# A change to a kernel

A Trainium2 kernel in raw Bass. Each change is traced through the code before it is run; then its result is given, and at the end why.

## The inputs

From the reference program:

~~~python
D_MODEL = 2048
BATCH = 1
SEQ = 256
DEPTH = 1
CTX_LEN = 256
GRID_W = 64
GLA_HEADS = 4
GLA_V_WIDTH = D_MODEL // 2
GLA_K_WIDTH = GLA_V_WIDTH // 2
GLA_HEAD_K = GLA_K_WIDTH // GLA_HEADS
GLA_HEAD_V = GLA_V_WIDTH // GLA_HEADS
GLA_GATE_RANK = 16
GLA_GATE_TEMP = 16.0
GLA_CHUNK = 64
HY_WIDTH = D_MODEL // 2
HY_EMB_DIM = 33
HY_FILTER_HIDDEN = 64
HY_N_INNER = 2
HY_FAST_DECAY = 0.3
HY_SLOW_DECAY = 1.5
HY_DECAY_TARGET = 1e-2
FFN_HIDDEN = ((8 * D_MODEL // 3 + 255) // 256) * 256
NORM_EPS = 1e-6
IN_SIZES = (GLA_K_WIDTH, GLA_K_WIDTH, GLA_V_WIDTH, GLA_GATE_RANK, GLA_GATE_RANK,
            GLA_V_WIDTH, 3 * HY_WIDTH, 2 * D_MODEL)
IN_WIDTH = sum(IN_SIZES)
IN_OFFSETS = tuple(sum(IN_SIZES[:i + 1]) for i in range(len(IN_SIZES) - 1))
CTX_COL_START = IN_SIZES[0]
CTX_COL_END = sum(IN_SIZES[:5])
kernel_name = "hybrid_gla_hyena_dit_layer"
~~~

The reference program's inputs, by name, type and shape:

~~~text
x: float32 [1, 256, 2048]
c: float32 [1, 2048]
ctx: float32 [1, 256, 2048]
c_ctx: float32 [2048]
w_ada: float32 [1, 2048, 12288]
b_ada: float32 [1, 12288]
norm_pre_mix: float32 [1, 2048]
norm_post_mix: float32 [1, 2048]
norm_pre_ffn: float32 [1, 2048]
norm_post_ffn: float32 [1, 2048]
w_in: float32 [1, 2048, 10272]
gla_wg_f: float32 [1, 16, 512]
gla_bg_f: float32 [1, 512]
gla_wg_b: float32 [1, 16, 512]
gla_bg_b: float32 [1, 512]
gla_norm: float32 [1, 256]
hy_short_w: float32 [1, 3, 3072]
hy_short_b: float32 [1, 3072]
hy_emb_w: float32 [1, 33, 64]
hy_emb_b: float32 [1, 64]
hy_mlp_w: float32 [1, 2, 64, 64]
hy_mlp_b: float32 [1, 2, 64]
hy_freq: float32 [1, 3, 64]
hy_out_w: float32 [1, 64, 2048]
hy_skip: float32 [1, 1024]
p_gla: float32 [1, 1024, 2048]
p_hy: float32 [1, 1024, 2048]
w_out: float32 [1, 2048, 2048]
ffn_gate: float32 [1, 2048, 5632]
ffn_up: float32 [1, 2048, 5632]
ffn_down: float32 [1, 5632, 2048]
~~~

## The kernel

This version passes the check below. Parts that the changes do not touch are left out, as marked.

~~~python
import math
from contextlib import ExitStack
import numpy as np
import concourse.bass as bass
from concourse import mybir
D, SEQ, CTX = 2048, 256, 256
HEADS, DK, DV, RANK = 4, 128, 256, 16
KW_, VW_ = HEADS * DK, HEADS * DV
CHUNK, TEMP = 64, 16.0
HY, EMB, HID = 1024, 33, 64
FFN = 5632
EPS = 1e-6
P = 128
KD = D // P
C_Q, C_K, C_V, C_LR = 0, KW_, 2 * KW_, 2 * KW_ + VW_
C_G = C_LR + 2 * RANK
C_ZH = C_G + VW_
C_MG = C_ZH + 3 * HY
K_ID, K_ONE, K_TRI, K_TRC, K_REL, K_FWD = 0, 128, 256, 640, 896, 1408
K_END = K_FWD + 1024
def layer(nc, x, c, ctxt, c_ctx, w_ada, b_ada, n_pre_mix, n_post_mix, n_pre_ffn, n_post_ffn, w_in,
          wg_f, bg_f, wg_b, bg_b, gla_norm, sh_w, sh_b, emb_w, emb_b, mlp_w, mlp_b, freq, out_w,
# ... lines 23 to 25 left out
    ALU, ACT = mybir.AluOpType, mybir.ActivationFunctionType
    MUL, ADD, SUB = ALU.mult, ALU.add, ALU.subtract
    es = ExitStack()
    with es:
        def sem(name):
            return es.enter_context(nc.semaphore(name))
        KB = 1024
        O_RAW, O_HI, O_LO, O_A2, O_ACC, O_GB = 0, 16 * KB, 32 * KB, 48 * KB, 56 * KB, 64 * KB
        O_HX, O_RC, O_M, O_C = 72 * KB, 104 * KB, 136 * KB, 192 * KB
        O_COL = O_C + K_END * 4
        O_EVC = O_COL + 1728
        ARENA = O_EVC + 2048
        es.enter_context(nc.sbuf_tensor("arena", [P, ARENA], u8))
        BASE = nc.sbuf_base - ARENA
        def at(name, off, shape, dt=f32):
            return nc.alloc_sbuf_tensor_at(name, shape, dt, offset=BASE + off)
# ... lines 42 to 46 left out
        grow = at("grow", O_GB, [P, D])
# ... lines 48 to 113 left out
        hx2 = at("hx2", O_HX, [P, KD, 512], f32r)
        hf = at("hf", O_M, [P, FFN // P, SEQ])
        ft = at("ft", O_M + 44 * KB, [P, 4, 512])
        hs = at("hs", O_RC + 16 * KB, [P, 4, 512], f32r)
        yo = at("yo", O_HX, [P, 2, D])
        junk2 = at("junk2", O_M, [P, 2, D])
        cp = at("cp", O_C, [P, K_END])
        col1 = at("col1", O_COL, [P, P])
        col2 = at("col2", O_COL + 512, [P, 112])
        modc = at("modc", O_COL + 960, [P, 6, KD])
        cs = at("cs", O_COL + 1344, [P, 2, KD])
        st = at("st", O_COL + 1472, [P, 40])
        pick = st[:, 36:39]
        eps = at("eps", O_COL + 1632, [P, 1])
        ident = cp[:, K_ID:K_ID + P]
        ones = cp[:, K_ONE:K_ONE + P]
# ... lines 130 to 135 left out
        G_NORM, SH_W, SH_B, SKIP, L_B, L_F = 0, 2, 74, 98, 106, 109
        ps = es.enter_context(nc.psum_tensor("ps", [P, 4096], f32))
        def bank(b, n=1):
            return ps[:, 512 * b:512 * (b + n)]
        def halves(b, part):
            return bank(b, 2).rearrange("p (t h n) -> p t h n", t=2, h=2)[:, :, part, :]
        kk_dram = nc.dram_tensor("kk_dram", [P, 4 * HY], f32, kind="Internal").ap()
        s_const = sem("s_const")
        s_vec = sem("s_vec")
        s_zero = sem("s_zero")
        s_pick = sem("s_pick")
        s_toks = sem("s_toks")
        s_win = sem("s_win")
        ada_in = [sem(f"ada_in{i}") for i in range(4)]
        ada_mm, ada_sum = sem("ada_mm"), sem("ada_sum")
        s_id, s_vec1 = sem("s_id"), sem("s_vec1")
        t_sem = {e: sem(f"start_{e}") for e in "pda"}
        m_pe, m_act, m_dve = sem("m_pe"), sem("m_act"), sem("m_dve")
        w_in_s = [sem(f"w_in{i}") for i in range(4)]
        hi_done, lo_done, mm_done = sem("hi_done"), sem("lo_done"), sem("mm_done")
        ev_act, ev_dve, gate_done = sem("ev_act"), sem("ev_dve"), sem("gate_done")
        x_sem = {e: sem(f"step_{e}") for e in "pda"}
        a2_in = [sem(f"a2_in{i}") for i in range(2)]
        a2_done = sem("a2_done")
        s_wgz, s_kks, s_kkl, s_inv = sem("s_wgz"), sem("s_kks"), sem("s_kkl"), sem("s_inv")
        s_row = [sem(f"s_row{i}") for i in range(4)]
        s_x1 = sem("s_x1")
        j_act, j_dve, j_pe = sem("j_act"), sem("j_dve"), sem("j_pe")
        j_sum, j_xn, w_sq = sem("j_sum"), sem("j_xn"), sem("w_sq")
        n_pe, n_act, n_dve = sem("n_pe"), sem("n_act"), sem("n_dve")
        f_act, f_add, f_up = sem("f_act"), sem("f_add"), sem("f_up")
        f_silu, f_dve = sem("f_silu"), sem("f_dve")
        hs_hi, hs_lo = sem("hs_hi"), sem("hs_lo")
        e_act, e_dve = sem("e_act"), sem("e_dve")
        y_done = sem("y_done")
        y_sq, y_row = sem("y_sq"), sem("y_row")
        s_out = sem("s_out")
        c_act, c_dve, c_pe = sem("c_act"), sem("c_dve"), sem("c_pe")
        GROUPS = ([("lr", 0, 4), ("kv", 0, 8), ("kv", 1, 8), ("kv", 2, 8)]
                  + [("q", i, 4) for i in range(2)] + [("g", i, 4) for i in range(4)]
                  + [("zh", i, 4) for i in (4, 5, 6, 7, 8, 9, 10, 11, 0, 1, 2, 3)]
                  + [("mg", i, 4) for i in range(16)] + [("p", i, 4) for i in range(8)]
                  + [("w", i, 16) for i in range(2)])
        UNITS = [(n, kind, i, q, q == cnt - 1) for n, (kind, i, cnt) in enumerate(GROUPS)
                 for q in range(cnt)]
        NM = len(UNITS)
        NG = FFN // 256
        NF = 8 * NG
        LAG = 3
        N_GRP = {kind: [n for n, gr in enumerate(GROUPS) if gr[0] == kind] for kind, _, _ in GROUPS}
        def last_unit(n):
            return sum(cnt for _, _, cnt in GROUPS[:n + 1]) - 1
        def banks_of(n):
            kind, i, _ = GROUPS[n]
            if kind == "lr":
                return 4
            if kind in ("kv", "p", "w"):
                return 4 * (i % 2)
            return 4 + 2 * (n % 2)
        STEPS = [("red", 0, 32, "pd"), ("decay", 1, 34, "pad"), ("ctxw", 0, 36, "pad"),
                 ("ctxs", 0, 38, "pa"), ("decay", 0, 41, "pad"), ("kstate", 0, 43, "pad"),
                 ("kturn", 0, 45, "pad")]
        for h in range(HEADS):
            STEPS += [("cum", h, 47 + 8 * h, "pad"), ("score", h, 50 + 8 * h, "pd"),
                      ("mix", h, 53 + 8 * h, "pa")]
        STEPS += [("sumsq", 0, 80, "pda"), ("onorm", 0, 82, "d"), ("onorm", 1, 84, "d"),
                  ("onorm", 2, 86, "d"), ("onorm", 3, 88, "d"), ("uturn", 0, 91, "pa"),
                  ("red", 1, 93, "pd")]
        STEPS += [("dft", i, 97 + 5 * i, "pd") for i in range(4)]
        STEPS += [("idft", 0, 118, "pd"), ("idft", 1, 122, "pd"), ("cut", 0, 128, "d"),
                  ("cut", 1, 134, "d"), ("red", 2, 153, "pd"), ("row", 0, 158, "d")]
        PLACE = {(0, 0): 0, (0, 2): 1, (1, 1): 2, (1, 2): 3, (0, 1): 4, (1, 0): 5}
        def stepno(name, i=0):
            return next(n for n, s in enumerate(STEPS) if s[:2] == (name, i))
        def steps_at(u):
            return [n for n, s in enumerate(STEPS) if s[2] == u]
        def upto(table, engine, n):
            return sum(engine in s[3] for s in table[:n + 1])
        def enter_step(eng, me, table, sems, n):
            order = table[n][3]
            k = order.index(me)
            for e in (order[:k] if k else "pda"):
                v = upto(table, e, n if k else n - 1)
                if v and (k or e != me):
                    eng.wait_ge(sems[e], v)
# ... lines 221 to 223 left out
        def a2_at(u):
            return [a for a, v in enumerate(A2_AT) if v == u]
        START = [("turn", 0, -9, "pda"), ("turn", 1, 3, "pd")]
        START += [("sine", i, 4 + 2 * i, "pda") for i in range(3)]
        START += [("filt", i, 10 + 2 * i, "pd") for i in range(2)]
        START += [("square", 0, 12, "a"), ("rows", 0, 15, "pa"), ("norm", 0, 17, "d"),
                  ("spec", 0, 18, "pa"), ("cols", 0, 21, "pd"), ("spec", 1, 22, "pa"),
                  ("rows", 1, 31, "pa"), ("cols", 1, 32, "pd")]
        def startno(name, i=0):
            return next(n for n, s in enumerate(START) if s[:2] == (name, i))
        EARLY = {0: (5, 8), 1: (9, 12)}
        def start_at(u):
            return [n for n, s in enumerate(START) if s[2] == u]
        N_ADA = 32
        ADA_PE = 1280
        def ada_done(eng, n):
            eng.wait_ge(ada_sum, 2 * n + 2)
            eng.wait_ge(ada_mm, n + 1)
        block = es.enter_context(nc.Block())
        def unit_source(u):
            n, kind, i, q, last = UNITS[u]
            w3 = w_in.rearrange("(k p) n -> p k n", p=P)
            if kind == "lr":
                return w3[:, 4 * q:4 * q + 4, C_LR:C_LR + P], 4
            if kind == "kv":
                return w3[:, 2 * q:2 * q + 2, C_K + 512 * i:C_K + 512 * (i + 1)], 2
            if kind in ("q", "g", "zh", "mg"):
                c0 = {"q": C_Q, "g": C_G, "zh": C_ZH, "mg": C_MG}[kind] + 256 * i
                return w3[:, 4 * q:4 * q + 4, c0:c0 + 256], 4
            if kind == "p":
                w = (p_gla if q < 2 else p_hy).rearrange("(k p) n -> p k n", p=P)
                return w[:, 4 * (q % 2):4 * (q % 2) + 4, 256 * i:256 * (i + 1)], 4
            return w_out.rearrange("(k p) n -> p k n", p=P)[:, q:q + 1, 1024 * i:1024 * (i + 1)], 1
        @block.sync
        def _(sp):
# ... lines 259 to 279 left out
            for uu in range(NM):
                if uu >= 4:
                    sp.wait_ge(hi_done, uu - 3)
                    sp.wait_ge(lo_done, uu - 3)
                srcw, kt_n = unit_source(uu)
                width = srcw.shape[1] * srcw.shape[2]
# ... lines 286 to 298 left out
            with sp.Fori(0, NG // 2) as it:
                for j in range(16):
                    w3 = (gate3, up3)[j // 4 % 2]
                    sp.wait_ge(hi_done, it * 16 + (NM + j - 3))
                    sp.wait_ge(lo_done, it * 16 + (NM + j - 3))
                    sp.dma_start(raw[:, j % 4, :].rearrange("p (k n) -> p k n", k=4),
                                 w3[:, 4 * (j % 4):4 * (j % 4) + 4,
                                    bass.ds(it * 512 + 256 * (j // 8), 256)]
                                 ).then_inc(w_in_s[j % 4], 16)
            with sp.Fori(0, FFN // P // 4) as it:
                for j in range(8):
                    sp.wait_ge(hi_done, it * 8 + (NM + NF + j - 3))
                    sp.wait_ge(lo_done, it * 8 + (NM + NF + j - 3))
                    sp.dma_start(raw[:, j % 4, :],
                                 w_down[bass.ds(it * 512 + P * (j // 2), P),
                                        1024 * (j % 2):1024 * (j % 2) + 1024]
                                 ).then_inc(w_in_s[j % 4], 16)
            for t in range(2):
                for hh in range(2):
                    sp.wait_ge(e_dve, 1 + 2 * t + hh)
                    sp.dma_start(out[P * t:P * (t + 1), 1024 * hh:1024 * (hh + 1)],
                                 yo[:, t, 1024 * hh:1024 * (hh + 1)]).then_inc(s_out, 16)
            sp.wait_ge(s_out, 64)
        @block.gpsimd
        def _(pool):
            pool.dma_start(outw[:], out_w).then_inc(s_win, 16)
            pool.dma_start(win[:], k_win.rearrange("(t p) n -> p t n", p=P)).then_inc(s_win, 16)
            pool.wait_ge(s_zero, 3)
            for dst, srcw in ((wgz[0:RANK, 0:KW_], wg_f), (wgz[RANK:2 * RANK, KW_:2 * KW_], wg_b),
                              (wgz[32:33, 0:KW_], bg_f), (wgz[32:33, KW_:2 * KW_], bg_b)):
                pool.dma_start(dst, srcw).then_inc(s_wgz, 16)
            pool.wait_ge(t_sem["a"], upto(START, "a", startno("spec", 1)))
            pool.dma_start(kk_dram, kk[:].rearrange("p a b n -> p (a b n)")).then_inc(s_kks, 16)
            for e in "pda":
                pool.wait_ge(x_sem[e], upto(STEPS, e, stepno("onorm", 3)))
            pool.wait_ge(s_kks, 16)
            pool.dma_start(kk2[:].rearrange("p a b n -> p (a b n)"), kk_dram).then_inc(s_kkl, 16)
            pool.dma_start(inv[:], k_inv.rearrange("k p n -> p k n")).then_inc(s_inv, 16)
            pool.wait_ge(x_sem["d"], upto(STEPS, "d", stepno("dft", 3)))
            pool.dma_start(grow[:], b_ada[:, 2 * D:3 * D].broadcast_to([P, D])).then_inc(s_row[0], 16)
            pool.wait_ge(x_sem["p"], upto(STEPS, "p", stepno("red", 2)))
            pool.dma_start(acc[:], n_post_mix.broadcast_to([P, D])).then_inc(s_row[1], 16)
            pool.wait_ge(ev_dve, N_GRP["w"][0])
            pool.dma_start(x1[:], x.rearrange("(t p) n -> p t n", p=P)).then_inc(s_x1, 16)
            pool.wait_ge(j_dve, 4)
            pool.dma_start(grow[:], b_ada[:, 5 * D:6 * D].broadcast_to([P, D])).then_inc(s_row[2], 16)
            pool.wait_ge(j_pe, 1)
            pool.dma_start(acc[:], n_post_ffn.broadcast_to([P, D])).then_inc(s_row[3], 16)
        @block.scalar
        def _(act):
            mine = [0]
            def link(ins):
                mine[0] += 1
                ins.then_inc(c_act, 1)
                act.wait_ge(c_act, mine[0])
# ... lines 354 to 364 left out
            def start_step(n):
# ... lines 366 to 373 left out
                elif name == "rows":
                    if i:
                        act.wait_ge(t_sem["p"], upto(START, "p", startno("cols")))
                    nc.scalar.activation(modrow[:], ps[0:2, 0:D], ACT.Copy).then_inc(done, 1)
                elif name == "spec":
                    nc.scalar.activation(kk[:, i].rearrange("p a n -> p (a n)"), bank(4, 4),
                                         ACT.Copy).then_inc(done, 1)
                elif name == "square":
# ... lines 382 to 385 left out
                    nc.scalar.activation(st[:, 4:8], st[:, 0:4], ACT.Sqrt, bias=eps[:, 0:1],
                                         scale=1.0 / D).then_inc(done, 1)
            for n in start_at(-9):
                if "a" in START[n][3]:
# ... lines 390 to 394 left out
            def cut_high(uu):
                act.wait_ge(w_in_s[uu % 4], 16 * (uu // 4 + 1))
                if uu >= 4:
                    act.wait_ge(mm_done, uu - 3)
                width = 512 if UNITS[uu][1] == "lr" else 1024
                nc.scalar.activation(hi[:, uu % 4, 0:width], raw[:, uu % 4, 0:width], ACT.Copy
                                     ).then_inc(hi_done, 1)
# ... lines 402 to 441 left out
            def gates(n):
                act.wait_ge(ev_dve, n + 1)
                i = GROUPS[n][1]
                nc.scalar.activation(mg[:, 2 * i:2 * i + 2], mg[:, 2 * i:2 * i + 2], ACT.Sigmoid
                                     ).then_inc(gate_done, 1)
            def step(n):
# ... lines 448 to 451 left out
                if name == "decay":
                    act.wait_ge(s_kks, 16)
                    link(nc.scalar.activation(flat_a, bank(0, 4), ACT.Abs))
                    link(nc.scalar.activation(flat_a, flat_a, ACT.Exp, scale=-1.0))
                    nc.scalar.activation(flat_a, flat_a, ACT.Ln, bias=1.0).then_inc(done, 1)
                elif name in ("ctxw", "kstate"):
                    nc.scalar.activation(flat_a, bank(0, 4), ACT.Exp).then_inc(done, 1)
# ... lines 459 to 464 left out
                elif name == "cum":
# ... lines 466 to 468 left out
                    nc.scalar.activation(em[:].rearrange("p a b n -> p (a b) n"), r, ACT.Exp,
                                         scale=-1.0).then_inc(done, 1)
                elif name == "mix":
                    nc.scalar.activation(ot[:, 2 * i:2 * i + 2, :],
                                         bank(0).rearrange("p (e n) -> p e n", e=2), ACT.Copy)
                    nc.scalar.activation(o2[:], bank(0).rearrange("p (e n) -> p e n", e=2),
                                         ACT.Square).then_inc(done, 1)
                elif name == "sumsq":
                    act.wait_ge(ev_dve, N_GRP["g"][-1] + 1)
                    nc.scalar.activation(ssq[:], ssq[:], ACT.Sqrt, bias=eps[:, 0:1], scale=1.0 / DV)
                    nc.scalar.activation(g[:], g[:], ACT.Silu).then_inc(done, 1)
                elif name == "uturn":
                    nc.scalar.activation(ut[:].rearrange("p a n -> p (a n)"), bank(0, 4), ACT.Copy
                                         ).then_inc(done, 1)
            for uu in range(NM):
                if uu not in EARLY:
                    cut_high(uu)
# ... lines 486 to 493 left out
            def first_high(uu):
                act.wait_ge(w_in_s[uu % 4], 16 * (uu // 4 + 1))
                act.wait_ge(mm_done, uu - 3)
                nc.scalar.activation(hi[:, uu % 4, :], raw[:, uu % 4, :], ACT.Copy
                                     ).then_inc(hi_done, 1)
            evac(N_GRP["w"][1])
            act.wait_ge(j_sum, 1)
            nc.scalar.activation(st[:, 18:20], st[:, 16:18], ACT.Sqrt, bias=eps[:, 0:1],
                                 scale=1.0 / D).then_inc(j_act, 1)
            for t in range(2):
                act.wait_ge(j_dve, 5 + t)
                nc.scalar.activation(xn[:, t, :], x1[:, t, :], ACT.Square,
                                     accum_out=st[:, 22 + t:23 + t]).then_inc(j_act, 1)
                if t == 0:
                    for uu in (NM, NM + 1):
                        first_high(uu)
            act.wait_ge(j_act, 3)
            nc.scalar.activation(st[:, 24:26], st[:, 22:24], ACT.Sqrt, bias=eps[:, 0:1],
                                 scale=1.0 / D).then_inc(j_act, 1)
            for uu in (NM + 2, NM + 3):
                first_high(uu)
            for j in range(KD):
# ... lines 516 to 518 left out
                nc.scalar.activation(evt2[:, j % 2, :], bank(4 + j % 4)[:, 0:256], ACT.Identity,
                                     bias=modc[:, 5, j:j + 1], scale=modc[:, 4, j:j + 1]
                                     ).then_inc(n_act, 1)
            def high_at(base_u, j, slot, it=None, per=16):
                uu = base_u + j
                off = 0 if it is None else it * per
                use = 0 if it is None else it * (per // 4 * 16)
                act.wait_ge(w_in_s[slot], use + 16 * (uu // 4 + 1))
                act.wait_ge(mm_done, off + (uu - 3))
                nc.scalar.activation(hi[:, slot, :], raw[:, slot, :], ACT.Copy).then_inc(hi_done, 1)
            with act.Fori(0, NG // 2) as it:
                for j in range(4, 20):
                    high_at(NM, j, j % 4, it)
                    if j in (10, 18):
                        k = (j - 10) // 8
                        act.wait_ge(mm_done, it * 16 + (NM + 8 * k + 8))
                        act.wait_ge(f_dve, it * 2 + (k + 1))
                        nc.scalar.activation(ft[:, 0].rearrange("p (t n) -> p t n", t=2),
                                             halves(4 * k, 1), ACT.Copy)
                        nc.scalar.activation(ft[:, 1].rearrange("p (t n) -> p t n", t=2),
                                             halves(4 * k + 2, 1), ACT.Copy).then_inc(f_act, 1)
                    if j in (11, 19):
                        k = (j - 11) // 8
                        act.wait_ge(f_add, it * 2 + (k + 1))
                        nc.scalar.activation(ft[:, 2], ft[:, 2], ACT.Silu).then_inc(f_silu, 1)
            def hidden_high(kt_i, slot, it=None):
                if kt_i >= 4:
                    if it is None:
                        act.wait_ge(mm_done, NM + NF + 2 * (kt_i - 3))
                    else:
                        act.wait_ge(mm_done, it * 8 + (NM + NF + 2 * (kt_i - 3)))
                src = hf[:, kt_i, :] if it is None else \
                    hf[:, bass.ds(it * 4 + kt_i, 1), :].rearrange("p a n -> p (a n)")
                nc.scalar.activation(hs[:, slot, 0:256], src, ACT.Copy).then_inc(hs_hi, 1)
            act.wait_ge(f_dve, 2)
            for k in range(2):
                hidden_high(k, k)
            for j in range(4, 8):
                if j % 2 == 0:
                    hidden_high(j // 2, j // 2)
                high_at(NM + NF, j, j % 4)
            with act.Fori(0, (FFN // P - 4) // 4) as it:
                for j in range(8, 16):
                    if j % 2 == 0:
                        hidden_high(j // 2, j // 2 % 4, it)
                    high_at(NM + NF, j, j % 4, it, 8)
            for t in range(2):
                act.wait_ge(y_done, t + 1)
                nc.scalar.activation(junk2[:, t, :], bank(4 * t, 4), ACT.Square,
                                     accum_out=st[:, 28 + t:29 + t]).then_inc(y_sq, 1)
            act.wait_ge(y_sq, 2)
            nc.scalar.activation(st[:, 30:32], st[:, 28:30], ACT.Sqrt, bias=eps[:, 0:1],
                                 scale=1.0 / D).then_inc(e_act, 1)
        @block.vector
        def _(dve):
            mine = [0]
            V = nc.vector
            def link(ins):
                mine[0] += 1
                ins.then_inc(c_dve, 1)
                dve.wait_ge(c_dve, mine[0])
            V.memset(vrow2[:], 0.0).then_inc(s_zero, 1)
            V.memset(eps[:], EPS).then_inc(s_zero, 1)
            for k, v in enumerate((1.0, 0.0, 1.0)):
                V.memset(pick[:, k:k + 1], v).then_inc(s_pick, 1)
            def start_step(n):
                name, i, _, order = START[n]
                enter_step(dve, "d", START, t_sem, n)
                done = t_sem["d"]
                if name == "turn":
                    if i == 0:
                        V.tensor_copy(col1[:], bank(4)[:, 0:P]).then_inc(done, 1)
                    else:
                        V.tensor_copy(col2[:], bank(5)[:, 0:112]).then_inc(done, 1)
                elif name == "sine":
                    big = 1.5 * 2.0 ** 23
                    link(V.tensor_scalar(hdt[:, 0, :], ps[0:HID, 2048:2304],
                                         col2[0:HID, L_B + i:L_B + i + 1],
                                         col2[0:HID, L_F + i:L_F + i + 1], ADD, MUL))
                    link(V.tensor_scalar(hdt[:, 1, :], hdt[:, 0, :], 1.0 / (2.0 * math.pi), big,
                                         MUL, ADD))
                    link(V.tensor_scalar(hdt[:, 1, :], hdt[:, 1, :], -big, None, ADD))
                    link(V.scalar_tensor_tensor(hdt[:, 2, :], hdt[:, 1, :], -TWO_PI[0],
                                                hdt[:, 0, :], MUL, ADD))
                    link(V.scalar_tensor_tensor(hdt[:, 0, :], hdt[:, 1, :], -TWO_PI[1],
                                                hdt[:, 2, :], MUL, ADD))
# ... lines 605 to 608 left out
                elif name == "filt":
# ... lines 610 to 616 left out
                    V.tensor_tensor(filt_o[:, i, :], filt_f[:], filt_b[:], SUB).then_inc(done, 1)
                elif name == "cols":
                    for k in range(2):
                        m = bank(4)[:, 0:2 * KD].rearrange("p (j k) -> p k j", k=2)[:, k, :]
# ... lines 621 to 628 left out
                elif name == "norm":
                    link(V.reciprocal(st[:, 8:12], st[:, 4:8]))
                    V.memset(wgz[:], 0.0).then_inc(s_zero, 1)
                    for t in range(4):
                        ins = V.tensor_scalar(toks[:, t, :], toks[:, t, :], st[:, 8 + t:9 + t],
                                              None, MUL)
                    ins.then_inc(done, 1)
# ... lines 636 to 654 left out
            def cut_low(slot, width=1024):
                V.tensor_tensor(lo[:, slot, 0:width], raw[:, slot, 0:width],
                                hi[:, slot, 0:width].bitcast(f32), SUB).then_inc(lo_done, 1)
            def unit_low(uu):
                dve.wait_ge(hi_done, uu + 1)
                cut_low(uu % 4, 512 if UNITS[uu][1] == "lr" else 1024)
# ... lines 661 to 725 left out
            def gated(i):
                dve.wait_ge(mm_done, last_unit(N_GRP["w"][i]) + 1)
                if i == 0:
                    dve.wait_ge(x_sem["d"], upto(STEPS, "d", stepno("row")))
                for t in range(2):
                    if t:
                        dve.wait_ge(w_sq, i + 1)
                    V.tensor_tensor(yt[:, t, 1024 * i:1024 * (i + 1)], bank(4 * i + 2 * t, 2),
                                    grow[:, 1024 * i:1024 * (i + 1)], MUL).then_inc(j_dve, 1)
            def a2(a):
                r = a % 32
# ... lines 737 to 750 left out
            def step(n):
# ... lines 752 to 762 left out
                elif name == "red":
                    dve.wait_ge(s_row[0], 16)
                    V.tensor_tensor(grow[:], bank(0, 4), grow[:], ADD).then_inc(done, 1)
                elif name == "row":
                    dve.wait_ge(s_row[1], 16)
                    V.tensor_tensor(grow[:], grow[:], acc[:], MUL).then_inc(done, 1)
                elif name == "decay":
                    dst = lac if i else la
# ... lines 771 to 850 left out
                elif name == "cut":
                    src, dst = ((ot, ohl), (yhy, yhl))[i]
                    link(V.tensor_copy(dst[:, :, 0:256], src[:]))
                    V.tensor_tensor(dst[:, :, 256:512], src[:], dst[:, :, 0:256].bitcast(f32), SUB
                                    ).then_inc(done, 1)
            for uu in range(NM):
                if uu not in EARLY:
                    unit_low(uu)
# ... lines 859 to 870 left out
            dve.wait_ge(ev_act, N_GRP["w"][1] + 1)
            V.tensor_tensor(st[:, 16:18], st[:, 12:14], st[:, 14:16], ADD).then_inc(j_sum, 1)
            dve.wait_ge(j_act, 1)
            link(V.reciprocal(st[:, 20:22], st[:, 18:20]))
            dve.wait_ge(s_x1, 16)
            dve.wait_ge(j_dve, 4)
            for t in range(2):
                V.scalar_tensor_tensor(x1[:, t, :], yt[:, t, :], st[:, 20 + t:21 + t],
                                       x1[:, t, :], MUL, ADD).then_inc(j_dve, 1)
            dve.wait_ge(j_pe, 1)
            dve.wait_ge(s_row[2], 16)
            V.tensor_tensor(grow[:], bank(0, 4), grow[:], ADD).then_inc(f_up, 2)
            dve.wait_ge(j_act, 4)
            link(V.reciprocal(st[:, 26:28], st[:, 24:26]))
            for k in range(2):
                cols = slice(1024 * k, 1024 * (k + 1))
                for t in range(2):
                    ins = V.tensor_scalar(xn[:, t, cols], x1[:, t, cols], st[:, 26 + t:27 + t],
                                          None, MUL)
                ins.then_inc(j_xn, 1)
            for j in range(KD):
                if j % 4 == 2:
                    dve.wait_ge(hi_done, NM + j // 4 + 1)
                    cut_low(j // 4)
                dve.wait_ge(n_act, j + 1)
                if j == 0:
                    dve.wait_ge(mm_done, NM)
                link(V.tensor_copy(hx2[:, j, 0:256], evt2[:, j % 2, :]))
                V.tensor_tensor(hx2[:, j, 256:512], evt2[:, j % 2, :],
                                hx2[:, j, 0:256].bitcast(f32), SUB).then_inc(n_dve, 1)
            dve.wait_ge(s_row[3], 16)
            dve.wait_ge(f_up, 2)
            V.tensor_tensor(grow[:], grow[:], acc[:], MUL).then_inc(f_dve, 1)
            def low_at(uu, slot, it=None, per=16):
                dve.wait_ge(hi_done, (uu + 1) if it is None else it * per + (uu + 1))
                cut_low(slot)
            with dve.Fori(0, NG // 2) as it:
                for j in range(4, 20):
                    low_at(NM + j, j % 4, it)
                    if j in (10, 18):
                        k = (j - 10) // 8
                        dve.wait_ge(f_act, it * 2 + (k + 1))
                        V.tensor_tensor(ft[:, 2].rearrange("p (t n) -> p t n", t=2),
                                        halves(4 * k, 0),
                                        ft[:, 0].rearrange("p (t n) -> p t n", t=2), ADD
                                        ).then_inc(f_add, 1)
                        V.tensor_tensor(ft[:, 3].rearrange("p (t n) -> p t n", t=2),
                                        halves(4 * k + 2, 0),
                                        ft[:, 1].rearrange("p (t n) -> p t n", t=2), ADD
                                        ).then_inc(f_up, 1)
                    if j in (11, 19):
                        k = (j - 11) // 8
                        dve.wait_ge(f_silu, it * 2 + (k + 1))
                        dve.wait_ge(f_up, it * 2 + (k + 3))
                        V.tensor_tensor(hf[:, bass.ds(it * 4 + 2 * k, 2), :],
                                        ft[:, 2].rearrange("p (t n) -> p t n", t=2),
                                        ft[:, 3].rearrange("p (t n) -> p t n", t=2), MUL
                                        ).then_inc(f_dve, 1)
            def hidden_low(kt_i, slot, it=None):
                dve.wait_ge(hs_hi, (kt_i + 1) if it is None else it * 4 + (kt_i + 1))
                src = hf[:, kt_i, :] if it is None else \
                    hf[:, bass.ds(it * 4 + kt_i, 1), :].rearrange("p a n -> p (a n)")
                V.tensor_tensor(hs[:, slot, 256:512], src, hs[:, slot, 0:256].bitcast(f32), SUB
                                ).then_inc(hs_lo, 1)
            for k in range(2):
                hidden_low(k, k)
            for j in range(4, 8):
                if j % 2 == 0:
                    hidden_low(j // 2, j // 2)
                low_at(NM + NF + j, j % 4)
            with dve.Fori(0, (FFN // P - 4) // 4) as it:
                for j in range(8, 16):
                    if j % 2 == 0:
                        hidden_low(j // 2, j // 2 % 4, it)
                    low_at(NM + NF + j, j % 4, it, 8)
            for t in range(2):
                dve.wait_ge(y_sq, t + 1)
                V.tensor_tensor(yo[:, t, :], bank(4 * t, 4), grow[:], MUL).then_inc(y_row, 1)
            dve.wait_ge(e_act, 1)
            link(V.reciprocal(st[:, 32:34], st[:, 30:32]))
            dve.wait_ge(y_row, 2)
            for t in range(2):
                for k in range(2):
                    cols = slice(1024 * k, 1024 * (k + 1))
                    V.scalar_tensor_tensor(yo[:, t, cols], yo[:, t, cols], st[:, 32 + t:33 + t],
                                           x1[:, t, cols], MUL, ADD).then_inc(e_dve, 1)
        @block.tensor
        def _(pe):
            mm, turn = nc.tensor.matmul, nc.tensor.transpose
            def start_step(n):
                name, i, _, order = START[n]
                enter_step(pe, "p", START, t_sem, n)
                done = t_sem["p"]
                if name == "turn" and i == 0:
                    pe.wait_ge(s_vec1, 16 * 6)
                    pe.wait_ge(s_id, 16)
                    turn(bank(4)[:, 0:P], vrow1[:], ident).then_inc(done, 1)
                elif name == "turn":
                    pe.wait_ge(s_vec, 16 * 7)
                    pe.wait_ge(s_const, 16 * 4)
                    turn(bank(5)[:, 0:112], vrow2[:], ident[0:112, 0:112]).then_inc(done, 1)
                elif name == "sine":
                    w, v = (embw[:], ztile[:]) if i == 0 else (mlpw[:, i - 1, :], hdn[:, (i - 1) % 2, :])
                    mm(ps[0:HID, 2048:2304], w, v, start=True, stop=True).then_inc(done, 1)
                elif name == "filt":
                    if i == 0:
                        pe.wait_ge(s_win, 32)
                    for k in range(4):
                        ins = mm(bank(4 + k), hdn[:, 0, P * i:P * (i + 1)],
                                 outw[:, 512 * k:512 * (k + 1)], start=True, stop=True)
                    ins.then_inc(done, 1)
                elif name == "spec":
                    for k, src in enumerate((filt_e, filt_o)):
                        for half in range(2):
                            for t in range(2):
                                ins = mm(bank(4 + 2 * k + half),
                                         fwd[:, t, 256 * k + P * i:256 * k + P * (i + 1)],
                                         src[:, t, 512 * half:512 * (half + 1)],
                                         start=(t == 0), stop=(t == 1))
                    ins.then_inc(done, 1)
                elif name == "rows":
# ... lines 992 to 998 left out
                    ins.then_inc(done, 1)
                elif name == "cols":
                    for j in range(KD):
                        ins = turn(bank(4)[:, 2 * j:2 * j + 2], modrow[:, P * j:P * (j + 1)],
# ... lines 1003 to 1022 left out
            def turn_tokens(j):
                if j >= 4:
                    pe.wait_ge(m_act, j - 3)
                for t in range(4):
                    ins = turn(bank(j % 4)[:, P * t:P * (t + 1)], toks[:, t, P * j:P * (j + 1)],
                               ident)
                ins.then_inc(m_pe, 1)
            def tile_products(b, slot, c0, feat, k, first, last):
                mm(bank(b), hi[:, slot, c0:c0 + P], feat[:, k, :], start=first, stop=False)
                return mm(bank(b)[:, 0:256], lo[:, slot, c0:c0 + P], feat[:, k, 0:256],
                          start=False, stop=last)
            def token_products(b, feat, t, k, slot, c0, first, last):
                h_, l_ = feat[:, k, P * t:P * (t + 1)], feat[:, k, 256 + P * t:256 + P * (t + 1)]
                w_h, w_l = hi[:, slot, c0:c0 + 512], lo[:, slot, c0:c0 + 512]
                mm(bank(b), h_, w_h, start=first, stop=False)
                mm(bank(b), h_, w_l, start=False, stop=False)
                return mm(bank(b), l_, w_h, start=False, stop=last)
            def unit(uu):
                n, kind, i, q, _ = UNITS[uu]
                b, slot = banks_of(n), uu % 4
                if q == 0:
# ... lines 1044 to 1050 left out
                    if kind == "kv" and i == 0:
                        pe.wait_ge(m_dve, KD)
                pe.wait_ge(lo_done, uu + 1)
                if kind == "lr":
                    for kq in range(4):
# ... lines 1056 to 1088 left out
            def step(n):
# ... lines 1090 to 1192 left out
                elif name == "dft":
                    f, half = i // 2, i % 2
                    for ri in range(2):
                        for t in range(2):
                            ins = mm(bank(ri), fwd[:, t, 256 * ri + P * f:256 * ri + P * (f + 1)],
                                     ut[:, t, 512 * half:512 * (half + 1)], start=(t == 0),
                                     stop=(t == 1))
                elif name == "idft":
# ... lines 1201 to 1208 left out
            def head_squares():
                for e in range(2):
                    ins = mm(bank(3)[:, 0:SEQ], ones, o2[:, e, :], start=(e == 0), stop=(e == 1))
                return ins
            for j in range(KD):
                turn_tokens(j)
                for uu, (_, after) in EARLY.items():
                    if after == j:
                        unit(uu)
            for uu in range(NM):
                if uu not in EARLY:
                    unit(uu)
# ... lines 1221 to 1226 left out
            for q in range(4):
                ins = mm(bank(q), ones, acc[:, 512 * q:512 * (q + 1)], start=True, stop=True)
            ins.then_inc(j_pe, 1)
            def ffn_unit(j, it=None):
                k, up, q = j // 8, j // 4 % 2, j % 4
                if j % 8 == 0:
                    pe.wait_ge(f_up, k + 1 if it is None else it * 2 + (k + 3))
                pe.wait_ge(lo_done, NM + j + 1 if it is None else it * 16 + (NM + 16 + j + 1))
                for kq in range(4):
                    if it is None and j < 4:
                        pe.wait_ge(n_dve, 4 * q + kq + 1)
                    for t in range(2):
                        ins = tile_products(4 * k + 2 * up + t, q, 256 * kq + P * t, hx2,
                                            4 * q + kq, q == kq == 0, 4 * q + kq == KD - 1)
                ins.then_inc(mm_done, 1)
# ... lines 1242 to 1247 left out
                if j >= 4:
                    pe.wait_ge(n_act, j - 3)
                for t in range(2):
                    ins = turn(bank(4 + j % 4)[:, P * t:P * (t + 1)], xn[:, t, P * j:P * (j + 1)],
                               ident)
                ins.then_inc(n_pe, 1)
                if j in (7, 11):
                    ffn_unit(j // 4 - 1)
            for j in range(2, 8):
                ffn_unit(j)
            pe.wait_ge(n_act, KD)
            for j in range(8, 16):
                ffn_unit(j)
            with pe.Fori(0, NG // 2 - 1) as it:
                for j in range(16):
                    ffn_unit(j, it)
            def down(kts, it=None):
                for kt_i in kts:
                    off = 0 if it is None else it
                    pe.wait_ge(hs_lo, (kt_i + 1) if it is None else it * 4 + (kt_i + 1))
                    for half in range(2):
                        uu = NM + NF + 2 * kt_i + half
                        pe.wait_ge(lo_done, (uu + 1) if it is None else it * 8 + (uu + 1))
                        for t in range(2):
                            for s in range(2):
                                ins = token_products(4 * t + 2 * half + s, hs, t, kt_i % 4,
                                                     uu % 4, 512 * s, kt_i == 0,
                                                     kt_i == FFN // P - 1)
                        ins.then_inc(mm_done, 1)
            pe.wait_ge(f_up, NG + 2)
            down(range(4))
            with pe.Fori(0, FFN // P // 4 - 2) as it:
                down(range(4, 8), it)
            down(range(FFN // P - 4, FFN // P - 1))
            kt_i = FFN // P - 1
            pe.wait_ge(hs_lo, kt_i + 1)
            pe.wait_ge(lo_done, NM + NF + 2 * kt_i + 2)
            for t in range(2):
                for half in range(2):
                    for s in range(2):
                        ins = token_products(4 * t + 2 * half + s, hs, t, kt_i % 4,
                                             2 * (kt_i % 2) + half, 512 * s, False, True)
                ins.then_inc(y_done, 1)
TWO_PI = (6.28125, float(np.float32(0.0019350051879882812)), 2 * math.pi - 6.28125 - 0.0019350051879882812)
def constants():
    f = np.float32
    j, i = np.meshgrid(np.arange(P), np.arange(P), indexing="ij")
    same = j // CHUNK == i // CHUNK
    tau = 1.0 / TEMP
    pack = np.zeros((P, K_END), f)
    pack[:, K_ID:K_ID + P] = j == i
    pack[:, K_ONE:K_ONE + P] = 1.0
    for n, m in enumerate((j > i, j < i, j >= 0)):
        pack[:, K_TRI + P * n:K_TRI + P * (n + 1)] = m * tau
    for n, m in enumerate((j > i, j < i)):
        pack[:, K_TRC + P * n:K_TRC + P * (n + 1)] = (m & same) * tau
    refs = (j % CHUNK <= CHUNK // 2 - 1, j % CHUNK >= CHUNK // 2)
    for n, m in enumerate((j <= i, j >= i)):
        up_to = (m & same).astype(f)
        pack[:, K_REL + 256 * n:K_REL + 256 * n + P] = (up_to - (refs[n] & same)) * tau
        pack[:, K_REL + 256 * n + P:K_REL + 256 * (n + 1)] = up_to * tau
    t, k = np.arange(SEQ)[:, None], np.arange(SEQ)[None, :]
    w = 2 * np.pi * (k + 0.5) * t / (2 * SEQ)
    fwd = np.concatenate([np.cos(w), -np.sin(w)], axis=1).astype(f)
    pack[:, K_FWD:] = fwd.reshape(2, P, 512).transpose(1, 0, 2).reshape(P, 1024)
    inv = np.concatenate([np.cos(w.T), -np.sin(w.T)], axis=0) / SEQ
    step = np.arange(SEQ - 1, dtype=f) / f(SEQ - 1)
    tt = np.concatenate([step, np.ones(1, f)])[:, None]
    wpos = f(2.0 * math.pi / SEQ) * np.arange(SEQ, dtype=f)[:, None]
    bands = (EMB - 1) // 2
    s2 = np.arange(bands - 1, dtype=f) / f(bands - 1)
    fr = np.concatenate([(f(1e-4) * (f(1) - s2) + f(bands - 1) * s2).astype(f), [f(bands - 1)]]).astype(f)[None, :]
    z = np.concatenate([tt, np.cos(fr * wpos), -np.sin(fr * wpos)], axis=-1).astype(f)
    lo_, hi_ = math.log(0.3) / 1e-2, math.log(1.5) / 1e-2
    s3 = np.arange(HY - 1, dtype=f) / f(HY - 1)
    deltas = np.abs(np.concatenate([f(lo_) * (f(1) - s3) + f(hi_) * s3, [f(hi_)]]).astype(f))
    win = np.exp(-tt * deltas[None, :]).astype(f)
    return {"k_pack": pack, "k_inv": inv.astype(f).reshape(4, P, SEQ),
            "k_zt": np.ascontiguousarray(z.T), "k_win": win}
_INS = ["x", "c", "ctx", "c_ctx", "w_ada", "b_ada", "norm_pre_mix", "norm_post_mix", "norm_pre_ffn",
# ... lines 1328 to 1330 left out
def kernel(**inputs):
# ... lines 1332 to 1334 left out
    from concourse.bass_utils import run_bass_kernel_spmd as _run
    nc = _bacc.Bacc("TRN2", target_bir_lowering=False, num_devices=1)
    arrays, args = {}, []
    for name in _INS:
# ... lines 1339 to 1346 left out
        args.append(nc.dram_tensor(f"in_{name}", a.shape, _mybir.dt.from_np(a.dtype),
                                   kind="ExternalInput").ap())
    for name, a in constants().items():
        arrays[name] = a
        args.append(nc.dram_tensor(name, a.shape, _mybir.dt.from_np(a.dtype),
                                   kind="ExternalInput").ap())
    args.append(nc.dram_tensor("out_0", (SEQ, D), _mybir.dt.float32, kind="ExternalOutput").ap())
    layer(nc, *args)
    r = _run(nc, [arrays], core_ids=[0])
    return r.results[0]["out_0"].reshape(1, SEQ, D)
~~~

## The check

Each version is built for the chip and then run in the instruction-level simulator with its race detector on. The run must end, and the outputs must be finite and agree with the reference within bounds. A version can fail by a data race, a semaphore race, a deadlock, NaN or inf, wrong values, a read of memory that it has not written, or a refusal by the build. The simulator fills memory that was never written with NaN and refuses most reads of bytes that still belong to an earlier tile. The race detector takes semaphore waits and drains, with what follows from them, as order. Queue order serves between TensorE's matmuls and transposes, except in the row-tile case below; on another engine it does not order a compute instruction's write after an earlier compute instruction's read, whatever the distance. It also counts as data races, when nothing orders them, two engines on one PSUM bank and 32-partition quadrant, reads included; two matmuls from different row tiles of one tiling mode into one bank and quadrant; and two Pool instructions in which different Q7 cores both read or both write the same 16 partitions, the cores being counted from each operand's start partition. A wait on an engine's compute instruction covers its earlier compute instructions. Most reads of SBUF or PSUM bytes last written under another tensor's name are refused, padding included.

## Change 1, to the kernel above

~~~diff
--- before.py
+++ after.py
@@ -168,7 +168,7 @@
         hs_hi, hs_lo = sem("hs_hi"), sem("hs_lo")
         e_act, e_dve = sem("e_act"), sem("e_dve")
         y_done = sem("y_done")
-        y_sq, y_row = sem("y_sq"), sem("y_row")
+        y_sq, y_row, y_sum = sem("y_sq"), sem("y_row"), sem("y_sum")
         s_out = sem("s_out")
         c_act, c_dve, c_pe = sem("c_act"), sem("c_dve"), sem("c_pe")
         GROUPS = ([("lr", 0, 4), ("kv", 0, 8), ("kv", 1, 8), ("kv", 2, 8)]
@@ -562,13 +562,20 @@
                     if j % 2 == 0:
                         hidden_high(j // 2, j // 2 % 4, it)
                     high_at(NM + NF, j, j % 4, it, 8)
-            for t in range(2):
-                act.wait_ge(y_done, t + 1)
-                nc.scalar.activation(junk2[:, t, :], bank(4 * t, 4), ACT.Square,
-                                     accum_out=st[:, 28 + t:29 + t]).then_inc(y_sq, 1)
-            act.wait_ge(y_sq, 2)
-            nc.scalar.activation(st[:, 30:32], st[:, 28:30], ACT.Sqrt, bias=eps[:, 0:1],
-                                 scale=1.0 / D).then_inc(e_act, 1)
+            nc.scalar.activation(st[:, 19:20], eps[:, 0:1], ACT.Sqrt)
+            for t, half, finished in ((0, 1, 1), (0, 0, 1), (1, 0, 2), (1, 1, 3)):
+                act.wait_ge(y_done, finished)
+                if (t, half) == (0, 0):
+                    act.wait_ge(y_row, 1)
+                nc.scalar.activation(junk2[:, t, 1024 * half:1024 * (half + 1)],
+                                     bank(4 * t + 2 * half, 2), ACT.Square,
+                                     accum_out=st[:, 28 + 2 * t + half:29 + 2 * t + half]
+                                     ).then_inc(y_sq, 1)
+                if half != t:
+                    continue
+                act.wait_ge(y_sum, t + 1)
+                nc.scalar.activation(st[:, 34 + t:35 + t], st[:, 32 + t:33 + t], ACT.Sqrt,
+                                     bias=eps[:, 0:1], scale=1.0 / D).then_inc(e_act, 1)
         @block.vector
         def _(dve):
             mine = [0]
@@ -943,17 +950,31 @@
                     if j % 2 == 0:
                         hidden_low(j // 2, j // 2 % 4, it)
                     low_at(NM + NF + j, j % 4, it, 8)
-            for t in range(2):
-                dve.wait_ge(y_sq, t + 1)
-                V.tensor_tensor(yo[:, t, :], bank(4 * t, 4), grow[:], MUL).then_inc(y_row, 1)
-            dve.wait_ge(e_act, 1)
-            link(V.reciprocal(st[:, 32:34], st[:, 30:32]))
-            dve.wait_ge(y_row, 2)
-            for t in range(2):
-                for k in range(2):
-                    cols = slice(1024 * k, 1024 * (k + 1))
-                    V.scalar_tensor_tensor(yo[:, t, cols], yo[:, t, cols], st[:, 32 + t:33 + t],
+            def scaled_row(t, half):
+                cols = slice(1024 * half, 1024 * (half + 1))
+                V.tensor_tensor(yo[:, t, cols], bank(4 * t + 2 * half, 2), grow[:, cols], MUL
+                                ).then_inc(y_row, 1)
+            def finish_tile(t):
+                dve.wait_ge(y_sq, 2 * t + 2)
+                V.tensor_tensor(st[:, 32 + t:33 + t], st[:, 28 + 2 * t:29 + 2 * t],
+                                st[:, 29 + 2 * t:30 + 2 * t], ADD).then_inc(y_sum, 1)
+                if t:
+                    scaled_row(1, 1)
+                dve.wait_ge(e_act, t + 1)
+                link(V.reciprocal(st[:, 12 + t:13 + t], st[:, 34 + t:35 + t]))
+                dve.wait_ge(y_row, 2 * t + 2)
+                for half in range(2):
+                    cols = slice(1024 * half, 1024 * (half + 1))
+                    V.scalar_tensor_tensor(yo[:, t, cols], yo[:, t, cols], st[:, 12 + t:13 + t],
                                            x1[:, t, cols], MUL, ADD).then_inc(e_dve, 1)
+            dve.wait_ge(y_done, 1)
+            scaled_row(0, 0)
+            dve.wait_ge(y_sq, 1)
+            scaled_row(0, 1)
+            finish_tile(0)
+            dve.wait_ge(y_sq, 3)
+            scaled_row(1, 0)
+            finish_tile(1)
         @block.tensor
         def _(pe):
             mm, turn = nc.tensor.matmul, nc.tensor.transpose
@@ -1278,16 +1299,20 @@
             down(range(4))
             with pe.Fori(0, FFN // P // 4 - 2) as it:
                 down(range(4, 8), it)
-            down(range(FFN // P - 4, FFN // P - 1))
-            kt_i = FFN // P - 1
-            pe.wait_ge(hs_lo, kt_i + 1)
-            pe.wait_ge(lo_done, NM + NF + 2 * kt_i + 2)
-            for t in range(2):
-                for half in range(2):
+            down(range(FFN // P - 4, FFN // P - 2))
+            def last_products(t, half):
+                for kt_i in (FFN // P - 2, FFN // P - 1):
+                    pe.wait_ge(hs_lo, kt_i + 1)
+                    pe.wait_ge(lo_done, NM + NF + 2 * kt_i + half + 1)
                     for s in range(2):
                         ins = token_products(4 * t + 2 * half + s, hs, t, kt_i % 4,
-                                             2 * (kt_i % 2) + half, 512 * s, False, True)
-                ins.then_inc(y_done, 1)
+                                             2 * (kt_i % 2) + half, 512 * s, False,
+                                             kt_i == FFN // P - 1)
+                return ins
+            last_products(0, 0)
+            last_products(0, 1).then_inc(y_done, 1)
+            last_products(1, 0).then_inc(y_done, 1)
+            last_products(1, 1).then_inc(y_done, 1)
 TWO_PI = (6.28125, float(np.float32(0.0019350051879882812)), 2 * math.pi - 6.28125 - 0.0019350051879882812)
 def constants():
     f = np.float32
~~~

### Trace

1. The hunks, in order.
- Hunk 1 adds the semaphore `y_sum`.
- Hunk 2 (ScalarE tail) adds a Sqrt from `eps` into `st[:, 19:20]`. It splits the two Squares into four of two banks each, with accumulators in `st` columns 28 to 31. It adds one Sqrt per tile, column 32+t to column 34+t, behind `y_sum`.
- Hunk 3 (VectorE tail) adds `scaled_row` (two banks times `grow` into `yo`) and `finish_tile` (add into column 32+t, reciprocal into column 12+t, final update of `yo`).
- Hunk 4 (TensorE tail) takes k-tile 42 out of `down`. `last_products` runs k-tiles 42 and 43 per (t, half), and `y_done` counts to 3.

2. TensorE counts. FFN // P = 44. `down(range(4))` covers 0 to 3, the loop of 9 trips covers 4 to 39, `down(range(40, 42))` covers 40 and 41, and `last_products` covers 42 and 43. With B = NM + NF, unit B + 2·kt + half sits in slot `uu % 4`. NF = 176. NM = 28 + 8 + 16 + 48 + 64 + 32 + 32 = 228, so B = 404, a multiple of 4. K-tile 42 uses units B+84 and B+85 in slots 0 and 1; `2 * (kt_i % 2) + half` gives 0 and 1. K-tile 43 gives 2 and 3, matching B+86 and B+87. The `hs` slots are 42 % 4 = 2 and 3. Each bank 4t + 2·half + s gets both k-tiles once, with `first` False and stop on k-tile 43.

3. Waits lost with the removed block. K-tile 42 no longer increments `mm_done`, so the final value falls from B+86 to B+84. Does any wait need more? The ScalarE loop has (44−4)//4 = 10 trips. On the last, it = 9 and j = 15: `act.wait_ge(mm_done, off + (uu - 3))` = 72 + B + 12 = B+84. `hidden_high(7, 3, it)` waits for 72 + B + 8 = B+80. The largest demand equals the final value, and it is reached after k-tile 41 half 1, which needs `lo_done` B+84 and `hs_lo` 42. The sync queue's FFN weight loads wait on `hi_done` and `lo_done` only, and no wait of that queue is on `mm_done`. No cycle forms. The `lo_done` waits in `last_products` run from B+85 to B+88, and the last `low_at` (72 + B + 15 + 1) produces B+88.

4. What `y_done` means. The Trainium skill, "PSUM — Partial Sum Buffer", states that matmuls start and complete in program order. Value 1 therefore means banks 0 to 3 are finished, 2 means banks 4 and 5, and 3 means banks 6 and 7. All increments come from one engine and sit on the matmul itself.

5. PSUM banks across engines. The same page warns that two engines on one bank and quadrant collide, reads included. Each pair is traced:
- Banks 0, 1: VectorE `scaled_row(0, 0)` after `y_done` 1. ScalarE's second Square is behind `act.wait_ge(y_row, 1)`, which is that instruction's increment.
- Banks 2, 3: ScalarE's first Square after `y_done` 1. VectorE `scaled_row(0, 1)` is behind `dve.wait_ge(y_sq, 1)`.
- Banks 4, 5: ScalarE's third Square after `y_done` 2. `scaled_row(1, 0)` is behind `dve.wait_ge(y_sq, 3)`.
- Banks 6, 7: the fourth Square after `y_done` 3. `scaled_row(1, 1)` sits in `finish_tile(1)` behind `y_sq` ≥ 4.
TensorE keeps writing banks 4 to 7 while banks 0 to 3 are read; those are different banks.

6. Is there a deadlock in the tail? ScalarE runs Square (0,1), then waits `y_row` 1, which needs only `y_done` 1. Square (0,0) brings `y_sq` to 2. Since half == t, it waits `y_sum` 1; VectorE's add needs `y_sq` 2, which is met. The Sqrt gives `e_act` 1. Square (1,0) brings `y_sq` to 3 and continues; Square (1,1) brings 4, then waits `y_sum` 2, produced after `y_sq` 4. `y_row` reaches 2 before `finish_tile(0)` waits for 2, and 4 before the wait for 4. `e_dve` counts t0h0, t0h1, t1h0, t1h1, matching `sp.wait_ge(e_dve, 1 + 2 * t + hh)`. Each semaphore has a single incrementing engine.

7. Columns of `st`. Accumulators: (0,1) to 29, (0,0) to 28, (1,0) to 30, (1,1) to 31. The add for t = 0 reads 28 and 29 after `y_sq` 2; for t = 1 it reads 30 and 31 after `y_sq` 4. Columns 32, 33 are read by the Sqrt after `y_sum`; columns 34, 35 by the reciprocal after `e_act`. `pick` is columns 36 to 38, untouched. The reciprocal's result is read as a scalar behind `link`. The sum of two half sums with `scale=1.0 / D` is the same mean.

8. Column 12+t is reused. Its earlier reader is VectorE's `tensor_tensor(st[:, 16:18], st[:, 12:14], st[:, 14:16], ADD).then_inc(j_sum, 1)`; queue order alone does not order the new write. ScalarE waits `j_sum` 1, increments `j_act`, and VectorE waits `j_act` 1 long before the tail. The earlier writer is in `evac`, which is left out; the printed `dve.wait_ge(ev_act, N_GRP["w"][1] + 1)` precedes that read.

9. The added Sqrt into column 19. Earlier writer: ScalarE's Sqrt into `st[:, 18:20]` with `j_act`, covered by `act.wait_ge(j_act, 3)`. Earlier reader: `link(V.reciprocal(st[:, 20:22], st[:, 18:20]))`; VectorE waits for it, then increments `j_dve` to 5, and ScalarE waits `j_dve` 5. The write is ordered after the read. No printed line reads column 19 afterwards. `eps` was already read by earlier ScalarE Sqrts, and √1e-6 is finite. Its neighbours touch `hi` and `junk2`.

10. Aliases. `junk2` covers 16 KiB from `O_M`, over `hf` rows 0 to 15 (1 KiB each). The last reads of those rows feed `hs_lo` 16, which TensorE waited for before `y_done` 1; `hidden_low` itself waits on `hs_hi`. The four Squares write disjoint parts. `yo` overlays `hx2`, read by FFN matmuls that precede `y_done` 1, and `dve.wait_ge(y_done, 1)` now gives that order directly. `grow` was last written with `f_dve` 1; ScalarE waits `f_dve`, its later `hs_hi` is waited by VectorE. The in-place update of `yo` is behind `dve.wait_ge(y_row, 2 * t + 2)`. The stores of tile 0 read other bytes than `scaled_row(1, ·)` writes.

11. Build. One more semaphore is added; the Trainium skill, "Trainium Architecture — The Big Picture", gives 256 per core, and the printed list is near 70. Shapes are [128, 1024] on each side of `scaled_row`, with one PSUM input. No memory grows.

12. Weighing. No step found a fault. The tightest count is `mm_done` B+84, met exactly. The riskiest new access is ScalarE reading banks 0 and 1 beside VectorE, closed by `act.wait_ge(y_row, 1)`; the mirror case on banks 2 and 3 is closed by `dve.wait_ge(y_sq, 1)`. The version is expected to pass.

Verdict before the run: it passes the check (chance of passing: 90 in 100).

### Result

The version passed the check. It also gave the right result on a Trainium2 chip.

## Why change 1 passed

A near version failed with a data race:

~~~text
PsumBankConflict: PSUM bank conflict (core 0): Activation READ(ps) and the earlier DVE READ(ps) both use PSUM bank 2, partitions 0-31, and nothing orders them: the earlier instruction is DVE instruction #1221 and engine Activation is only synchronized with DVE instructions through #1219.
Prior Instruction I-4723 : DVE TensorTensor out=[dt.float32@yo_124_set+1024:[[4096, 128], [1, 1024]]] in=[dt.float32@ps_set+1024:[[4096, 128], [1, 1024]], dt.float32@grow_54_set+1024:[[2048, 128], [1, 1024]]] op=AluOpType.mult  update:S[y_row]++1
[cut]
~~~

From that version to this one:

~~~diff
--- before.py
+++ after.py
@@ -566,4 +566,6 @@
             for t, half, finished in ((0, 1, 1), (0, 0, 1), (1, 0, 2), (1, 1, 3)):
                 act.wait_ge(y_done, finished)
+                if (t, half) == (0, 0):
+                    act.wait_ge(y_row, 1)
                 nc.scalar.activation(junk2[:, t, 1024 * half:1024 * (half + 1)],
                                      bank(4 * t + 2 * half, 2), ACT.Square,
@@ -968,9 +970,9 @@
             dve.wait_ge(y_done, 1)
             scaled_row(0, 0)
+            dve.wait_ge(y_sq, 1)
             scaled_row(0, 1)
             finish_tile(0)
-            dve.wait_ge(y_done, 2)
+            dve.wait_ge(y_sq, 3)
             scaled_row(1, 0)
-            dve.wait_ge(y_done, 3)
             finish_tile(1)
         @block.tensor
~~~

The riskiest place is the new tail, where ScalarE's Squares and VectorE's `scaled_row` read the same PSUM banks. The Trainium skill, "PSUM — Partial Sum Buffer", states that two engines on one bank and quadrant collide, reads against reads included, and the message applies that rule.

In the near version both engines started on `y_done` 1 alone. The message names I-4723, a VectorE multiply into `yo` at offset 1024 from `ps` at offset 1024. At 512 columns a bank that is banks 2 and 3, so `scaled_row(0, 1)`. The ScalarE read of bank 2 is the Square for (0, 1), the only printed tail read of that bank on that engine. Nothing ordered the two.

The passing version puts `dve.wait_ge(y_sq, 1)` before `scaled_row(0, 1)`, so that multiply follows the first Square. `act.wait_ge(y_row, 1)` holds the Square of banks 0 and 1 behind `scaled_row(0, 0)`. `dve.wait_ge(y_sq, 3)` replaces a `y_done` wait and holds `scaled_row(1, 0)` behind the Square of banks 4 and 5. Banks 6 and 7 were already covered by `dve.wait_ge(y_sq, 2 * t + 2)`, which asks for 4 at t = 1, so the dropped `y_done` 3 wait was redundant. Conflicts on banks 0, 1 and 4, 5 without their waits follow from the same rule: not run separately.

The trace in hindsight. The forecast was right. Step 5 decided it: it paired every bank's two readers with a wait, including `dve.wait_ge(y_sq, 1)`, whose absence the near version's message shows. The pass settles the exact `mm_done` count of step 3 (final B+84, largest demand 72 + B + 12) and the reuse of column 12+t in step 8, whose earlier writer was placed in the left-out `evac`. Step 9's claim about later reads of column 19 covered printed lines only.

To carry over. When a change splits a PSUM result so that ScalarE and VectorE read it in parts, list both readers of each bank and find a semaphore between the two readers; a shared wait on the matmul orders neither reader against the other.
